# A change to a kernel

A Trainium2 kernel in raw Bass. Each change is traced through the code before it is run; then its result is given, and at the end why.

## The inputs

From the reference program:

~~~python
D_MODEL = 1024
BATCH = 1
SEQ = 512
DEPTH = 1
HEAD_DIM = 128
HEADS_PER_GROUP = 4
DILATION_GROUPS = ((128, 1), (512, 4), (2048, 16))
N_GROUPS = 3
ATT_WIDTH = HEADS_PER_GROUP * HEAD_DIM
QKV_WIDTH = N_GROUPS * ATT_WIDTH
BAND_BLOCK = 128
LRU_WIDTH = D_MODEL
LRU_BLOCKS = 16
LRU_BLOCK_DIM = LRU_WIDTH // LRU_BLOCKS
CONV_WIDTH = 4
LRU_C = 8.0
N_BRANCHES = 2
NORM_EPS = 1e-6
NEG_INF = -1e30
SPLIT_SIZES = (QKV_WIDTH, QKV_WIDTH, QKV_WIDTH, ATT_WIDTH, LRU_WIDTH, LRU_WIDTH, N_BRANCHES * D_MODEL)
IN_WIDTH = 3 * QKV_WIDTH + ATT_WIDTH + 2 * LRU_WIDTH + N_BRANCHES * D_MODEL
DEPTH_2 = 2
HEAD_DIM_2 = 64
GM_GROUPS = 4
GM_CHUNK = 128
GM_WIDTH = GM_GROUPS * HEAD_DIM_2
DA_HEADS = 4
DA_QK_DIM = HEAD_DIM_2 // 2
DA_V_DIM = HEAD_DIM_2
DA_QK_WIDTH = DA_HEADS * 2 * DA_QK_DIM
DA_WIDTH = DA_HEADS * DA_V_DIM
NSA_HEADS = 8
NSA_KV_GROUPS = 2
NSA_WIDTH = NSA_HEADS * HEAD_DIM_2
NSA_KV_WIDTH = NSA_KV_GROUPS * HEAD_DIM_2
CMP_LEN = 32
CMP_STRIDE = 16
SLC_LEN = 64
def setup_inputs(seed=0):
    out = dict(first_inputs(seed))
    for name, value in second_inputs(seed + 1).items():
        if name != "x":
            out[name + "_2"] = value
    return out
def setup_inputs(seed=0):
    import zlib
    import numpy as np
    out = dict(_drawn_inputs(seed))
    spreads = {}
    factors = {'b_mod': 4.075,
     'g_pre': 3.17,
     'conv_b': 6.705,
     'b_rg': 64.0,
     'b_ig': 52.069,
     'g_post': 3.913,
     'gm_ln_g_2': 8.0,
     'gm_b_s_2': 2.962,
     'da_lambda_2': 8.0,
     'da_sub_g_2': 6.299,
     'nsa_cmp_pe_2': 48.731}
    for name, (base, spread) in spreads.items():
        noise = np.random.default_rng([zlib.crc32(name.encode()), seed]).standard_normal(out[name].shape)
        drawn = base * np.exp(spread * noise) if base else spread * noise
        out[name] = __import__('jax').numpy.asarray(drawn.astype(out[name].dtype))
    for name, factor in factors.items():
        out[name] = (out[name] * factor).astype(out[name].dtype)
    return out
~~~

## The kernel

This version passes the check below. Parts that the changes do not touch are left out, as marked.

~~~python
import math
import numpy as np
import concourse.bass as bass
from concourse import mybir
F32 = mybir.dt.float32
F32R = mybir.dt.float32r
ALU = mybir.AluOpType
ACT = mybir.ActivationFunctionType
AX = mybir.AxisListType.X
NEG = -1.0e30
BIG = 3.0e38
EPS = 1e-6
# ... lines 13 to 15 left out
FULL, H0, H1 = slice(0, 512), slice(0, 256), slice(256, 512)
# ... lines 17 to 68 left out
    def up(self, key, by=1):
        self.n += by
        self.new[key] = self.n
        return self.sem, by
# ... lines 73 to 76 left out
class Eng(Sig):
# ... lines 78 to 80 left out
    def up(self, key, lets=None):
        if lets is not None:
            self.let[lets] = (self.name, key)
        return super().up(key)
    def wait_ge(self, sig, key):
        v = sig.value(key)
        if v > self.seen.get(sig.name, 0):
            self.e.wait_ge(sig.sem, v)
            self.seen[sig.name] = v
# ... lines 90 to 96 left out
        before, self.held[i], self.at[key] = self.held[i], key, i
# ... lines 98 to 103 left out
def weight_units():
    u = {}
    W = ("w_in", 0)
    def add(name, w, c0, n, k0=0, nk=NK, kind="split"):
        u[name] = ([((w, c0, n, k0, nk), 0, n)], nk, n, kind)
# ... lines 109 to 115 left out
    for jp in range(2):
        for jj in range(2):
            j = jp * 2 + jj
            for g in range(3):
                u["qk", j, g] = ([((W, o + g * 512 + j * 128, 128, 0, NK), 128 * w, 128) for w, o in enumerate((O_Q, O_K))],
# ... lines 121 to 132 left out
    for l in range(2):
        W = ("w_in_2", l)
        for i in range(2):
            st = ("f", l, i)
            wg, wu, wd = (("ffn_" + n, l, i) for n in ("w_gate_2", "w_up_2", "w_down_2"))
            for g, (f0, nf) in enumerate(GROUPS):
# ... lines 139 to 161 left out
            for o, rows in (("o1", O1_ROWS), ("o2", O2_ROWS)):
                for hf in range(2):
                    u[o, l, hf] = ([((("w_out_2", l), hf * 512, 512, r, 1), 0, 512, k) for k, r in enumerate(rows)], 4, 512,
# ... lines 165 to 203 left out
NSA_ITEMS = [(c, b, br) for c in range(4) for b in (3, 0, 2, 1) for br in range(2)]
ALL = (0, 1, 2, 3, 4, 5, 6, 7)
B_DENSE, B_AUX = (0, 1, 2, 3), (4, 5, 6, 7)
# ... lines 207 to 213 left out
def build(nc, A, out, old):
    new = {}
    pe, act, dve, pool, sp = (Eng(nc, e, n, old, new) for e, n in (
# ... lines 217 to 219 left out
    def sig(name):
        return Sig(nc, name, old, new)
# ... lines 222 to 293 left out
    ks, kw = here("ks", 1024), here("kw", 1024)
# ... lines 295 to 327 left out
    index = {n: i for i, n in enumerate(names)}
    split = [i for i, n in enumerate(names) if units[n][3] != "raw"]
# ... lines 330 to 333 left out
    for n_, i in enumerate(i for i in split if i not in extra and i not in place_of):
# ... lines 335 to 339 left out
    raw_in = [sig(f"raw{i}_in") for i in range(2)]
    w_hi, w_lo = sig("w_hi"), sig("w_lo")
    unit_end = new.setdefault("unit_end", {})
    upto = {"sp": 0, "act": 0, "dve": 0}
    def wview(w, c0, n, k0, nk):
# ... lines 345 to 347 left out
        return a.rearrange("(c p) n -> p c n", p=128)[:, k0:k0 + nk, c0:c0 + n]
# ... lines 349 to 360 left out
    def sp_raw(limit):
        while upto["sp"] <= min(limit, len(names) - 1):
            i = upto["sp"]
            parts, nk, n, kind = units[names[i]]
            if i >= 2:
                if i - 2 in place_of:
                    sp.wait_ge(w_lo, (i - 2, halves(i - 2) - 1))
                else:
                    sp.wait_ge(pe, unit_end[names[i - 2], 0])
            for part, o0, w, *at_k in parts:
                k0, k1 = (at_k[0], at_k[0] + part[4]) if at_k else (0, nk)
                nc.sync.dma_start(view(raw[i % 2], nk, n)[:, k0:k1, o0:o0 + w], wview(*part)).then_inc(
                    *raw_in[i % 2].up(i, 16))
            upto["sp"] += 1
# ... lines 375 to 429 left out
    def dense(name, fills, u, m0, src, nk, ready=None, rows=range(NK), cols=FULL, hook=None):
        hi, lo = src
        for j, k in enumerate(rows[:nk]):
            if ready:
                ready(k)
            for i, (key, t) in enumerate(fills):
# ... lines 436 to 443 left out
    def natural(name, key, t, u, tb2, hook=None):
        for i in range(2):
            sl = slice((tb2 * 2 + i) * 128, (tb2 * 2 + i) * 128 + 128)
# ... lines 447 to 464 left out
    ada = [(st, j) + job for st in ("b", ("f", 0, 0), ("f", 0, 1), ("f", 1, 0)) for j, job in enumerate(plan[st])]
    ada_no = {(st, j): n for n, (st, j, *_) in enumerate(ada)}
    ada_end = {st: ada_no[st, len(plan[st]) - 1] if plan[st] else None for st in plan}
    side_in = [sig(f"side{i}_in") for i in range(3)]
# ... lines 469 to 481 left out
    def sp_ada(n):
# ... lines 483 to 485 left out
        if same:
            sp.wait_ge(dve, ("acc", same[-1]))
# ... lines 488 to 623 left out
    ld_res, ld_v = [sig(f"res{i}_in") for i in range(2)], [sig(f"vec{g}_in") for g in range(len(groups))]
    ld_x, ld_mw = [sig(f"x{i}_in") for i in range(4)], [[sig(f"mw{q}{a}_in") for a in range(2)] for q in range(4)]
    ld_wg = sig("gates_in")
# ... lines 627 to 636 left out
    def sp_start():
# ... lines 638 to 648 left out
        sp.wait_ge(pool, "wg0")
# ... lines 650 to 741 left out
    def dve_start():
# ... lines 743 to 776 left out
        for i, u in enumerate(upad):
# ... lines 778 to 854 left out
    def pe_gates_of(c):
        br, bi = bank(("br", c), B_AUX), bank(("bi", c), B_AUX)
        pe.wait_ge(ld_wg, 0)
        pe.wait_ge(dve, ("conv", c))
        nc.tensor.matmul(br[:, :], wrg[:, c * 128:c * 128 + 128], uc[c % 4][:, :], start=True, stop=True).then_inc(
            *pe.up(("br", c)))
# ... lines 861 to 867 left out
    def act_gates_of(p):
# ... lines 869 to 875 left out
        for c in (2 * p, 2 * p + 1):
            act.wait_ge(pe, ("br", c))
            if c >= 4:
                act.wait_ge(dve, ("scan", c - 4))
            nc.scalar.activation(la[c % 4][:, :], ps.of(("br", c))[:, :], use(ACT.Tanh), scale=0.5,
                                 bias=half_b[:, c:c + 1]).then_inc(*act.up(("r", c), lets=("br", c)))
# ... lines 882 to 946 left out
    def pe_recurrent():
        fills = {p: [(("U", c), bank(("U", c), B_DENSE)) for c in (2 * p, 2 * p + 1)] for p in range(2)}
        us = {}
        def part(p, q):
            if p not in us:
                us[p] = unit(("U", p))
            for k in (2 * q, 2 * q + 1):
                pe.wait_ge(dve, ("h", "b1", k))
                for i, (key, t) in enumerate(fills[p]):
# ... lines 956 to 988 left out
        for s, name in enumerate(B_UNITS):
# ... lines 990 to 999 left out
    def pe_b_ada(s, ring):
        for n, when in enumerate(B_WHEN):
            if when + 2 == s:
                pe_ada(n, ring)
    def dve_b_mod(s):
        for n, when in enumerate(B_WHEN):
            if when + 3 == s:
                dve_mod(n)
    def dve_b_ada(s):
        for n, when in enumerate(B_WHEN):
            if when == s:
                dve_ada(n)
    def sp_b_ada(s):
        for n, when in enumerate(B_WHEN):
            if when == s + 1:
                if n == 0:
                    sp.wait_ge(dve, ("a", "b", 7))
                if n == 8:
                    sp.wait_ge(pe, ended(("pb", 3)))
# ... lines 1019 to 1061 left out
    def dve_recurrent():
# ... lines 1063 to 1091 left out
        for s, name in enumerate(B_UNITS):
# ... lines 1093 to 1103 left out
    def sp_recurrent():
        for name in LRU_UNITS[1:]:
            sp_raw(index[name] + 2)
        for s, name in enumerate(B_UNITS):
# ... lines 1108 to 1112 left out
    ld_gm = sig("gm_in")
    ATT_ORDER = [(j, b, n0) for j in range(4) for b, n0, _ in ATT_PARTS]
    ATT_NO = {p: i for i, p in enumerate(ATT_ORDER)}
# ... lines 1116 to 1129 left out
    def pe_att(j):
# ... lines 1131 to 1140 left out
        def values(b, n0, n1):
# ... lines 1142 to 1145 left out
            for i, (g, kb, _) in enumerate(blocks(b)[n0:n1]):
# ... lines 1147 to 1154 left out
        before = None
        for b, n0, n1 in ATT_PARTS:
            t = bank(("at", j, b, n0), A_TR)
            pe.wait_ge(act, ("ae", j, b))
            for i, (_, _, off) in enumerate(blocks(b)[n0:n1]):
# ... lines 1160 to 1250 left out
        before = None
# ... lines 1252 to 1390 left out
    def sp_attention():
        sp.wait_ge(dve, ("acc", 6))
# ... lines 1393 to 1539 left out
    def ffn_units(st):
        n = 0
        for g, (f0, nf) in enumerate(GROUPS):
# ... lines 1543 to 1549 left out
    def pe_ffn(st):
        first = ada_no.get((st, 0), 0)
        for n, name in ffn_units(st):
# ... lines 1553 to 1561 left out
            else:
                _, _, g, q = name
                nf = GROUPS[g][1]
                if g == 2 and q == 2:
                    us = [("d", st, g, q_) for q_ in (2, 2, 3, 3)]
                    us = [(n_, unit(n_)) for n_ in us]
                    pe_tail(st, after(st), [(n_, u, i % 2 * 128) for i, (n_, u) in enumerate(us)], nf, range(nf))
# ... lines 1569 to 1593 left out
                for f in (name[2], name[2] + 1):
                    act.wait_ge(pe, ("g", st, f))
                    if f >= 4:
                        act.wait_ge(dve, ("a", st, f - 4))
                    nc.scalar.activation(tmp[f % 4][:, :], ps.of(("g", st, f))[:, :], use(ACT.Silu)).then_inc(
                        *act.up(("silu", st, f), lets=("g", st, f)))
            elif name[0] == "u":
                for f in (name[2], name[2] + 1):
                    g = min(f // 8, 2)
                    if g:
                        act.wait_ge(pe, ("d", st, g - 1, 7))
                    act_split((st, f), f - GROUPS[g][0], tmp[f % 4][:, :], ("mul", st, f))
            elif name[2] == 2:
                q = name[3]
                if q == 0 and plan[st]:
                    act.wait_ge(pe, ("ada", ada_end[st]))
                if q < 2:
                    for c in (2 * q, 2 * q + 1):
                        act_square(after(st), c, 2, ("x", "d", st, 2, c))
                elif q == 2:
                    act_tail(st, after(st))
    def dve_mu(st, k):
        l = st[1]
        md = mod[1 + l]
        nc.vector.scalar_tensor_tensor(mu, md[:, (k + 1) * 8:(k + 2) * 8], 1.0, V(f"norm_g{l}", k // 3 * 8, 8), ALU.add,
                                       ALU.mult).then_inc(*dve.up(("mu", st)))
        dve.wait_ge(dve, PREV)
    def tail_gain(st):
        return None if st is None else hg if st[0] == "f" else mod[1 + st[1]][:, 40:48]
    def dve_ffn(st):
        _, l, i = st
        md = mod[1 + l]
        k, b4 = 6 * i, before(st)
        add = md[:, k * 8:k * 8 + 8]
        first = ada_no.get((st, 0), 0)
        dve.wait_ge(dve, PREV)
        dve_mu(st, k)
        dve_to_h(st, add, b4, tail_gain(b4))
        nc.vector.tensor_scalar(hg, md[:, (k + 2) * 8:(k + 3) * 8], 0.5, None, ALU.mult).then_inc(*dve.up(("hg_", st)))
        for n, name in ffn_units(st):
            if n == 0:
                if b4 is None:
                    dve_x(1, {})
                dve_modulate(st, 1, mu, add, None, rs2 if b4 is None else rstd)
            if name[2:] != (2, 3):
                dve_w(name)
            if n < len(plan[st]):
                dve_ada(first + n)
            if name[0] == "u":
                for f in (name[2], name[2] + 1):
                    t = tmp[f % 4][:, :]
                    dve.wait_ge(pe, ("u", st, f))
                    dve.wait_ge(act, ("silu", st, f))
                    nc.vector.tensor_tensor(t, t, ps.of(("u", st, f))[:, :], ALU.mult).then_inc(
                        *dve.up(("mul", st, f), lets=("u", st, f)))
                    dve_split((st, f), f - GROUPS[min(f // 8, 2)][0], t)
            elif name[0] == "d":
                _, _, g, q = name
                if g == 2 and q == 2:
                    dve_tail(st, after(st), hg)
                elif (g, q) != (2, 3):
                    for c in (2 * q, 2 * q + 1):
                        dve_xup(st, ("d", st, g, c), c, 2, hg)
                        if g == 2 and c > 1:
                            dve_nacc(after(st), c - 1, 2)
                    if g == 2 and q == 1:
                        dve_nacc(after(st), 3, 2)
            if 0 <= n - 3 < len(plan[st]):
                dve_mod(first + n - 3)
    def sp_ffn(st):
        first, b4 = ada_no.get((st, 0), 0), before(st)
        for n, name in ffn_units(st):
            sp_raw(index[name] + 2)
            for j in ([0, 1] if n == 0 else [n + 1]):
                if j < len(plan[st]):
                    if j == 0:
                        if b4 is None:
                            sp.wait_ge(pe, ("wo", 7, 1))
                        elif b4[0] == "m":
                            sp.wait_ge(pe, ended(("o2", b4[1], 1)))
# ... lines 1674 to 1679 stand in the diff
        return tmp[p % 2 * 2], tmp[p % 2 * 2 + 1]
    def rope_where(l, p):
        if p < 4:
            t = cst["R32"], dat[:, 0:512], dat[:, 512:1024]
        else:
            t = cst["R64"], NC_, NS_
        every = slice(0, 128)
        if p < 2:
            d = [(every, dq[:, p * 512:p * 512 + 512])]
        elif p < 4:
            d = [(every, dk[:, (p - 2) * 512:(p - 2) * 512 + 512])]
# ... lines 1691 to 1699 stand in the diff
        if p >= 2:
            act.wait_ge(dve, ("rd", l, p - 2))
        nc.scalar.activation(pair(p)[0][:, :], ps.of(key)[:, :], ACT.Copy).then_inc(*act.up(("rq", l, p), lets=key))
    def pe_rope(l, p):
        t = bank(("rr", l, p), M_ROPE)
        pe.wait_ge(act, ("rq", l, p))
        nc.tensor.matmul(t[:, :], rope_where(l, p)[0][0], pair(p)[0][:, :], start=True, stop=True).then_inc(
            *pe.up(("rr", l, p)))
    def dve_rope(l, p):
        (_, cos, sin), dsts = rope_where(l, p)
        q0, q1 = pair(p)
        dve.wait_ge(ld_da if p < 4 else ld_l2, l)
        dve.wait_ge(act, ("rq", l, p))
        nc.vector.tensor_tensor(q1[:, :], q0[:, :], cos, ALU.mult).then_inc(*dve.up(("rc", l, p)))
        dve.wait_ge(pe, ("rr", l, p))
        dve.wait_ge(dve, PREV)
        nc.vector.tensor_tensor(q0[:, :], ps.of(("rr", l, p))[:, :], sin, ALU.mult).then_inc(
            *dve.up(("rs", l, p), lets=("rr", l, p)))
        dve.wait_ge(dve, PREV)
        for i, (r, d) in enumerate(dsts):
            nc.vector.tensor_tensor(d, q0[r, :], q1[r, :], ALU.add).then_inc(
                *dve.up(("rd", l, p) if i == len(dsts) - 1 else ("rd", l, p, i)))
    DSC, NSC = 32.0 ** -0.5, 0.125
    def pe_da(l):
        od = [None]
        def step(s):
            if s < 16:
                c, b, par = DA_ITEMS[s]
                w = (b + 1) * 128
                for m in range(2):
                    t = bank(("ds", l, s, m), M_SC)
                    pe.wait_ge(dve, ("rd", l, 3))
                    r = slice((par * 2 + m) * 32, (par * 2 + m) * 32 + 32)
                    nc.tensor.matmul(t[:, 0:w], dq[r, c * 512 + b * 128:c * 512 + b * 128 + 128],
                                     dk[r, c * 512:c * 512 + w], start=True, stop=True).then_inc(*pe.up(("ds", l, s, m)))
            n = s - 5
            if 0 <= n < 16 and n % 2 == 0:
                c, b, _ = DA_ITEMS[n]
                if n % 8 == 0:
                    od[0] = bank(("od", l, c), M_OD)
                for par in range(2):
                    pe.wait_ge(*da_copier(l, n + par))
                pe.wait_ge(act, ("dvn", l, 1))
                pe.wait_ge(dve, ("dvn", l, 0))
                for i in range(b + 1):
                    for par in range(2):
                        hd = c * 2 + par
                        m = nc.tensor.matmul(od[0][par * 64:par * 64 + 64, b * 128:b * 128 + 128],
                                             dvn[:, i * 256 + hd * 64:i * 256 + hd * 64 + 64],
                                             da_P[(n + par) % 4][:, i * 128:i * 128 + 128], start=i == 0, stop=i == b)
                m.then_inc(*pe.up(("dav", l, n + 1)))
            n = s - 3
            if 0 <= n < 16:
                c, b, par = DA_ITEMS[n]
                t = bank(("dt", l, n), M_TR)
                pe.wait_ge(dve, ("dc", l, n))
                for i in range(b + 1):
                    m = turn(t[:, i * 128:i * 128 + 128], E5[2 * n % 7][:, i * 128:i * 128 + 128])
                m.then_inc(*pe.up(("dt", l, n)))
            if s in (12, 20):
                c = s // 20
                t = bank(("db", l, c), M_SC[1:] if c else M_ROPE)
                pe.wait_ge(act, ("dsq", l, c))
                nc.tensor.matmul(t[:, :], cst["bones"], nacc[:, :], start=True, stop=True).then_inc(*pe.up(("db", l, c)))
        for s in range(22):
            step(s)
            yield
    da_P = tmp[4:7] + exs[:1]
    def da_copier(l, n):
        return (act if n % 2 == 0 else dve), ("dp", l, n)
    def da_copy(e, l, n):
        if not 0 <= n < 16 or da_copier(l, n)[0] is not e:
            return
        w = (DA_ITEMS[n][1] + 1) * 128
        e.wait_ge(pe, ("dt", l, n))
        if n >= 4:
            e.wait_ge(pe, ("dav", l, (n - 4) // 2 * 2 + 1))
        src, pt = ps.of(("dt", l, n))[:, 0:w], da_P[n % 4][:, 0:w]
        if e is act:
            nc.scalar.activation(pt, src, ACT.Copy).then_inc(*act.up(("dp", l, n), lets=("dt", l, n)))
# ... lines 1780 to 1906 left out
        t = bank(("ht", l, m), N_TR if m else M_ROPE)
        pe.wait_ge(dve, ("h5", l, m))
        for hc in range(2):
            i = turn(t[:, hc * 64:hc * 64 + 64], gmb[0:64, hc * 128:hc * 128 + 128])
        i.then_inc(*pe.up(("ht", l, m)))
    def act_hidden_turn(l, m):
        act.wait_ge(pe, ("ht", l, m))
        nc.scalar.activation(hid[m][:, :], ps.of(("ht", l, m))[:, 0:128], ACT.Copy).then_inc(
            *act.up(("hid", l, m), lets=("ht", l, m)))
    def pe_kc(l):
        t = bank(("hk", l), M_ROPE)
        pe.wait_ge(ld_w2, l)
        pe.wait_ge(act, ("hid", l, 0))
        for half in range(2):
            for hc in range(2):
                i = nc.tensor.matmul(t[half * 64:half * 64 + 64, 0:64], w2_of(0)[:, hc, :], hid[0][:, hc * 64:hc * 64 + 64],
                                     start=hc == 0, stop=hc == 1)
        i.then_inc(*pe.up(("hk", l)))
    def act_kc(l):
        act.wait_ge(pe, ("hk", l))
        nc.scalar.activation(lamt[:, 0:64], ps.of(("hk", l))[:, 0:64], ACT.Copy).then_inc(*act.up(("ka", l), lets=("hk", l)))
    def pe_kc_turn(l):
        t = bank(("kr", l), M_ROPE)
        pe.wait_ge(act, ("ka", l))
        nc.tensor.matmul(t[:, 0:64], cst["R64"], lamt[:, 0:64], start=True, stop=True).then_inc(*pe.up(("kr", l)))
    def dve_kc(l):
        def g2(a):
            return a.rearrange("p (g c) -> p g c", g=2)
        ka, kb, kc = lamt[:, 0:64], lamt[:, 64:128], lamt[:, 128:192]
        cb, sb2 = (t.unsqueeze(1).to_broadcast((128, 2, 32)) for t in (CC, CS))
        dve.wait_ge(ld_l2, l)
        dve.wait_ge(act, ("ka", l))
        nc.vector.tensor_tensor(g2(kb), g2(ka), cb, ALU.mult).then_inc(*dve.up(("kb", l)))
        dve.wait_ge(pe, ("kr", l))
        nc.vector.tensor_tensor(g2(kc), g2(ps.of(("kr", l))[:, 0:64]), sb2, ALU.mult).then_inc(
            *dve.up(("kcs", l), lets=("kr", l)))
        dve.wait_ge(dve, PREV)
        dve.wait_ge(pool, ("zn", l))
        for par in range(2):
            r = slice(par * 64, par * 64 + 64)
            nc.vector.tensor_tensor(kcz[r, par * 64:par * 64 + 64], lamt[r, 64:128], lamt[r, 128:192], ALU.add).then_inc(
                *dve.up(("kc", l, par)))
    def pe_vc(l):
        t = bank(("hv", l), N_AUX)
        pe.wait_ge(ld_w2, l)
        pe.wait_ge(act, ("hid", l, 1))
        for g in range(2):
            for hc in range(2):
                for q in range(4):
                    i = nc.tensor.matmul(t[q * 32:q * 32 + 32, g * 64:g * 64 + 64],
                                         hid[1][:, hc * 64 + g * 32:hc * 64 + g * 32 + 32], w2_of(1)[:, hc, :],
                                         start=hc == 0, stop=hc == 1)
        i.then_inc(*pe.up(("hv", l)))
    def dve_vc(l):
        at4 = (128, 2, 4, 64)
        dve.wait_ge(pe, ("hv", l))
        nc.vector.tensor_tensor(VB[:, :].rearrange("p (g q d) -> p g q d", g=2, q=4),
                                ps.of(("hv", l))[:, 0:128].rearrange("p (g d) -> p g d", g=2).unsqueeze(2).to_broadcast(at4),
                                cst["quad"].unsqueeze(1).unsqueeze(3).to_broadcast(at4), ALU.mult).then_inc(
                                    *dve.up(("vb", l), lets=("hv", l)))
    def pe_gates(l):
        t = bank(("gt", l), M_ROPE)
        pe.wait_ge(act, ("ng", l))
        for tb in range(4):
            m = turn(t[:, tb * 128:tb * 128 + 128], pair(10)[0][:, tb * 128:tb * 128 + 128])
        m.then_inc(*pe.up(("gt", l)))
    def nsa_E(s, par):
        return (E5[0:6] + exs)[2 * (s % 4) + par]
    def nsa_P(s, par):
        return tmp[3 + 2 * (s % 2) + par]
    EC = E5[6]
    def pe_nsa(l):
        oc = {}
        def compressed(c, start):
            g = c // 2
            pe.wait_ge(dve, ("vb", l))
            pe.wait_ge(act, ("pc", l, 3))
            return nc.tensor.matmul(oc[c][:, :], VB[:, c * 128:c * 128 + 128], pcT[:, g * 512:g * 512 + 512],
                                    start=start, stop=True, skip_group_check=not start)
        def scores(s):
# ... lines 1987 to 1997 stand in the diff
            for par in range(2):
                t = bank(("nt", l, n, par), N_TR)
                pe.wait_ge(dve, ("nn", l, n, par))
                for i in range(b + 1):
                    m = turn(t[:, i * 128:i * 128 + 128], nsa_E(n, par)[:, i * 128:i * 128 + 128])
                m.then_inc(*pe.up(("nt", l, n, par)))
        def values(n):
            c, b, br = NSA_ITEMS[n]
            g = c // 2
            if n % 8 == 0:
                oc[c] = bank(("oc", l, c), N_OC[c % 2:c % 2 + 1])
                if c:
                    compressed(c, True)
                else:
                    nc.tensor.matmul(oc[c][:, :], cst["C"][:, 0:128], cst["C"], start=True, stop=True)
            for par in range(2):
                pe.wait_ge(*nsa_copier(l, n, par))
            pe.wait_ge(dve, ("vsw", l, 0))
            pe.wait_ge(act, ("vsw", l, 1))
            for i in range(b + 1):
                v = vsw[:, i * 256 + br * 128 + g * 64:i * 256 + br * 128 + g * 64 + 64]
                for par in range(2):
                    m = nc.tensor.matmul(oc[c][par * 64:par * 64 + 64, b * 128:b * 128 + 128], v,
                                         nsa_P(n, par)[:, i * 128:i * 128 + 128], start=False, stop=i == b,
                                         skip_group_check=True)
            m.then_inc(*pe.up(("nv", l, n)))
        for s in range(36):
            if s < 32:
                scores(s)
            if 0 <= s - 3 < 32:
                turns(s - 3)
            if 0 <= s - 4:
                values(s - 4)
            if s == 2:
                pe_hidden_turn(l, 1)
            if s in (3, 5, 7, 9):
                b = (s - 3) // 2
                t = bank(("ct", l, b), N_TR)
                pe.wait_ge(dve, ("cn", l, b))
                for g in range(2):
                    m = turn(t[:, g * 128:g * 128 + 128], EC[:, g * 128:g * 128 + 128])
                m.then_inc(*pe.up(("ct", l, b)))
            if s in (1, 3, 5, 7):
                b = s // 2
                t = bank(("cs", l, b), N_AUX)
                pe.wait_ge(dve, ("kc", l, 1))
                for c in range(4):
                    kz = kcz[:, :].rearrange("p (a g c) -> p a g c", a=2, g=2)[:, :, c // 2, :]
                    m = nc.tensor.matmul(t[:, c * 64:c * 64 + 64].rearrange("p (a c) -> p a c", a=2),
                                         nq[:, c * 512 + b * 128:c * 512 + b * 128 + 128], kz, start=True, stop=True)
                m.then_inc(*pe.up(("cs", l, b)))
            if s == 4:
                pe_vc(l)
            if s == 5:
                t = bank(("wt", l), N_TR)
                pe.wait_ge(pool, ("tril", l, 3))
                for g in range(4):
                    m = turn(t[:, g * 128:g * 128 + 128], tmp[2][:, g * 128:g * 128 + 128])
                m.then_inc(*pe.up(("wt", l)))
            if s == 6:
                t = bank(("bs", l), N_TR)
                pe.wait_ge(ld_bs, l)
                for g in range(4):
                    m = nc.tensor.matmul(t[g % 2 * 64:g % 2 * 64 + 64, g // 2 * 128:g // 2 * 128 + 128], ones[0:1, 0:64],
                                         tmp[0][0:1, g * 128:g * 128 + 128], start=True, stop=True)
                m.then_inc(*pe.up(("bs", l)))
            if s == 11:
                compressed(0, False).then_inc(*pe.up(("oc", l, 0)))
            if s in (14, 16):
                c = s // 16
                bo = bank(("bo", l, c), N_OC[0:1])
                pe.wait_ge(act, ("wt", l))
                for tb in range(4):
                    tb2, i = tb // 2, tb % 2
                    pe.wait_ge(dve, ("gm", l, tb2))
                    for g in (2 * c, 2 * c + 1):
                        m = nc.tensor.matmul(bo[g % 2 * 64:g % 2 * 64 + 64, tb * 128:tb * 128 + 128],
                                             tmp[1 + tb2][:, i * 256 + g * 64:i * 256 + g * 64 + 64],
                                             wsT[:, g * 128:g * 128 + 128], start=True, stop=True)
                m.then_inc(*pe.up(("bo", l, c)))
# ... lines 2078 to 2080 left out
    def nsa_copy(e, l, n):
        if not 0 <= n < 32:
            return
        par = 1 if e is act else 0
# ... lines 2085 to 2089 left out
        if e is act:
            act.wait_ge(dve, ("rd", l, 9))
# ... lines 2092 to 2097 left out
    def dve_nsa(l):
        g4 = gates[:, :].rearrange("p (t h r) -> p t h r", t=4, r=3)
        e3 = EC[:, 0:256].rearrange("p (h c) -> p h c", h=8)
        def smallest(s):
            c, b, br = NSA_ITEMS[s]
# ... lines 2103 to 2111 left out
        def norm(n):
            c, b, br = NSA_ITEMS[n]
            w = (b + 1) * 128
            for par in range(2):
                st, q = sts[2 * (n % 8) + par], b * 24 + (2 * c + par) * 3 + 1 + br
# ... lines 2117 to 2203 left out
    def act_nsa(l):
        for s in range(36):
            if s < 32:
                c, b, br = NSA_ITEMS[s]
# ... lines 2208 to 2349 left out
    def act_mixer(l):
# ... lines 2351 to 2388 left out
        act.wait_ge(dve, ("rd", l, 8))
# ... lines 2390 to 2409 left out
        for m in range(2):
# ... lines 2411 to 2413 left out
            act.wait_ge(dve, ("rd", l, 9))
# ... lines 2415 to 2481 left out
        steps(3)
        dve_w(("nq", l, 1), 2, 0)
        steps(1)
        dve_rope(l, 6)
        dve_w(("nq", l, 1), 2)
        steps(1)
        dve_rope(l, 7)
        dve_hidden(l, 0)
        gx1 = dve_gx(l, 1)
        for _ in range(3):
            steps(1)
            next(gx1)
        dve_hidden_silu(l, 0)
        dve_w(("kk", l), 2, 0)
        steps(1)
        for _ in gx1:
            pass
        dve_rope(l, 8)
        dve_w(("kk", l), 2)
        steps(1)
        dve_rope(l, 9)
        steps(2)
        dve_w(("ng", l), 2)
        steps(1)
        dve.wait_ge(act, ("gte", l))
        nc.vector.tensor_scalar(gates[:, :], gates[:, :], 1.0, None, ALU.add).then_inc(*dve.up(("gates1", l)))
        dve.wait_ge(dve, PREV)
        nc.vector.reciprocal(gates[:, :], gates[:, :]).then_inc(*dve.up(("gates", l)))
        steps(2)
        dve_nat("vv", l, vsw)
        dve_w(("vv", l))
        for _ in da:
            pass
        dve_kc(l)
        nsa = dve_nsa(l)
        for name in (("gv", l), ("gu", l)):
            next(nsa)
            dve_w(name, 1, 0)
            next(nsa)
            dve_w(name)
            for _ in range(6):
                next(nsa)
        for c in range(NK):
            for _ in range(2):
                next(nsa)
            if c % 4 < 2:
                dve_w(("o1", l, c // 4), 1, c % 4)
            dve_xup(st, ("o1", l, c), c, 2, gain)
        dve_w(("o2", l, 0))
        for _ in nsa:
            pass
        dve_w(("o2", l, 1))
        nxt = after(st)
        for c in range(4):
            dve_xup(st, ("o2", l, c), c, 2, gain)
            if c > 1:
                dve_nacc(nxt, c - 1, 2)
        dve_nacc(nxt, 3, 2)
        dve_tail(st, nxt, gain)
    def pool_mixer(l):
        b4 = ("f", l, 0)
        if plan[b4]:
            pool.wait_ge(dve, ("acc", ada_end[b4]))
        nc.gpsimd.memset(kcz[:, :], 0.0).then_inc(*pool.up(("zn", l)))
        pool.wait_ge(ld_ws, l)
        w4 = tmp[2][:, :].rearrange("p (g s) -> p g s", g=4)
        for g in range(4):
            nc.gpsimd.tensor_tensor(w4[:, g, :], w4[:, g, :], cst["tril"], ALU.mult).then_inc(*pool.up(("tril", l, g)))
    def sp_mixer(l):
        b4 = ("f", l, 0)
        sp_raw(index["dq", l] + 2)
        sp.wait_ge(pe, ("t", b4, 7, 1))
        nc.sync.dma_start(dat[:, :], A["k_da"]).then_inc(*ld_da.up(l, 16))
        if plan[b4]:
            sp.wait_ge(dve, ("acc", ada_end[b4]))
        nc.sync.dma_start(lamt[:, 0:128], A["da_lambda_2"][l:l + 1].rearrange("o a b -> o (a b)").to_broadcast(
            (128, 128))).then_inc(*ld_lam.up(l, 16))
        nc.sync.dma_start(l2t[:, :], A["k_l2"]).then_inc(*ld_l2.up(l, 16))
        for m in range(2):
            nc.sync.dma_start(w2_of(m), A["nsa_cmp_w2_2"][l, m].rearrange("(c p) n -> p c n", p=128)).then_inc(
# ... lines 2562 to 2567 stand in the diff
        for n in names[index["vv", l]:index["o2", l, 1] + 1]:
            sp_raw(index[n] + 2)
    outs = [sig(f"out{i}") for i in range(8)]
    def pe_end():
        pe_sums("end", 1)
        for tb in range(4):
            for hf in range(2):
                key = ("out", tb, hf)
                t = bank(key, F_DENSE)
                for c in range(4):
                    pe.wait_ge(dve, ("fin", tb // 2, hf * 4 + c))
                    m = turn(t[:, c * 128:c * 128 + 128], x[:, hf * 4 + c, tb * 128:tb * 128 + 128])
                m.then_inc(*pe.up(key))
    def act_end():
        b4 = ("f", 1, 1)
        act_rstd("end", 0, ("nrm", "end", 0), ("nrm", "end", 0))
        for c in TAIL:
            act_square("end", c, 1, ("x", "t", b4, c, 1))
        act_rstd("end", 1, ("nrm", "end", 1), ("nrm", "end", 1))
        for tb in range(4):
            for hf in range(0 if tb < 2 else 1, 2):
                key = ("out", tb, hf)
                act.wait_ge(pe, key)
                nc.scalar.activation(end_slot(2 * tb + hf)[:, :], ps.of(key)[:, :], ACT.Copy).then_inc(
                    *act.up(key, lets=key))
    def end_slot(i):
        return E5[i] if i < 7 else tmp[6]
    def dve_end():
        second = dve_second("end", ("f", 1, 1), hg)
        for hv in range(2):
            cols = COLS[hv]
            dve.wait_ge(dve, PREV)
            dve.wait_ge(act, ("rstd", "end", hv))
            for c in range(NK):
                nc.vector.scalar_tensor_tensor(x[:, c, cols], x[:, c, cols], V("final_g", c, 1), rstd[:, cols], ALU.mult,
                                               ALU.mult).then_inc(*dve.up(("fin", hv, c)))
                if hv == 0:
                    for f in second.get(c, ()):
                        f()
        for tb in (2, 3):
            key = ("out", tb, 0)
            dve.wait_ge(pe, key)
            nc.vector.tensor_copy(end_slot(2 * tb)[:, :], ps.of(key)[:, :]).then_inc(*dve.up(key, lets=key))
    def sp_end():
        for tb in range(4):
            for hf in range(2):
                i = tb * 2 + hf
                sp.wait_ge(act if hf or tb < 2 else dve, ("out", tb, hf))
                nc.sync.dma_start(out[0, tb * 128:tb * 128 + 128, hf * 512:hf * 512 + 512], end_slot(i)[:, :]).then_inc(
                    *outs[i].up(0, 16))
        for o_ in outs:
            sp.wait_ge(o_, 0)
    def pe_program():
        pe_start()
        pe_recurrent()
        pe_attention()
        pe_out()
        for l in range(2):
            pe_ffn(("f", l, 0))
            pe_mixer(l)
            pe_ffn(("f", l, 1))
        pe_end()
    def act_program():
        act_start()
        act_recurrent()
        act_attention()
        act_out()
        for l in range(2):
            act_ffn(("f", l, 0))
            act_mixer(l)
            act_ffn(("f", l, 1))
        act_end()
    def dve_program():
        dve_start()
        dve_recurrent()
        dve_attention()
        dve_out()
        for l in range(2):
            dve_ffn(("f", l, 0))
            dve_mixer(l)
# ... lines 2648 to 2690 left out
~~~

## The check

Each version is built for the chip and then run in the instruction-level simulator with its race detector on. The run must end, and the outputs must be finite and agree with the reference within bounds. A version can fail by a data race, a semaphore race, a deadlock, NaN or inf, wrong values, a read of memory that it has not written, or a refusal by the build. The simulator fills memory that was never written with NaN and refuses most reads of bytes that still belong to an earlier tile. The race detector takes semaphore waits and drains, with what follows from them, as order. Queue order serves between TensorE's matmuls and transposes, except in the row-tile case below; on another engine it does not order a compute instruction's write after an earlier compute instruction's read, whatever the distance. It also counts as data races, when nothing orders them, two engines on one PSUM bank and 32-partition quadrant, reads included; two matmuls from different row tiles of one tiling mode into one bank and quadrant; and two Pool instructions in which different Q7 cores both read or both write the same 16 partitions, the cores being counted from each operand's start partition. A wait on an engine's compute instruction covers its earlier compute instructions. Most reads of SBUF or PSUM bytes last written under another tensor's name are refused, padding included.

## Change 1, to the kernel above

~~~diff
--- before.py
+++ after.py
@@ -1674,6 +1674,7 @@
                     sp_ada(first + j)
     ld_da, ld_l2, ld_lam, ld_w2 = sig("da_in"), sig("l2_in"), sig("lam_in"), sig("w2_in")
     ld_ws, ld_bs = sig("ws_in"), sig("bs_in")
+    cross_in = [sig(f"cross{i}_in") for i in range(2)]
     PAIR = {("dq", 0): 0, ("dq", 1): 1, ("dk", 0): 2, ("dk", 1): 3, ("n0", 0): 4, ("n0", 1): 5, ("n1", 0): 6,
             ("n1", 1): 7, ("kk", 0): 8, ("kk", 1): 9, ("ng", 0): 10}
     def pair(p):
@@ -1691,9 +1692,7 @@
         elif p < 8:
             d = [(every, nq[:, (p - 4) * 512:(p - 4) * 512 + 512])]
         else:
-            kd = (ks, kw)[p - 8]
-            d = [(slice(g * 64, g * 64 + 64), kd[par * 64:par * 64 + 64, g * 512:g * 512 + 512])
-                 for g in range(2) for par in range(2)]
+            d = [(every, (ks, kw)[p - 8][:, 0:512])]
         return t, d
     def act_rope(l, key, p):
         act.wait_ge(pe, key)
@@ -1987,11 +1986,13 @@
             c, b, br = NSA_ITEMS[s]
             w, g = (b + 1) * 128, c // 2
             pe.wait_ge(dve, ("rd", l, 9))
+            pe.wait_ge(cross_in[br], l)
             t = [bank(("ns", l, s, par), N_SC) for par in range(2)]
             for par in range(2):
                 r = slice(par * 64, par * 64 + 64)
+                k0 = (g ^ par) * 512
                 nc.tensor.matmul(t[par][:, 0:w], nq[r, c * 512 + b * 128:c * 512 + b * 128 + 128],
-                                 (ks, kw)[br][r, g * 512:g * 512 + w], start=True, stop=True).then_inc(
+                                 (ks, kw)[br][r, k0:k0 + w], start=True, stop=True).then_inc(
                                      *pe.up(("ns", l, s, par)))
         def turns(n):
             b = NSA_ITEMS[n][1]
@@ -2562,6 +2563,11 @@
                 *ld_w2.up(l, 16))
         for n in names[index["dk", l]:index["vv", l]]:
             sp_raw(index[n] + 2)
+        for n, kd in enumerate((ks, kw)):
+            sp.wait_ge(dve, ("rd", l, 8 + n))
+            for par in range(2):
+                r, o = slice(par * 64, par * 64 + 64), slice(64 - par * 64, 128 - par * 64)
+                nc.sync.dma_start(kd[r, 512:1024], kd[o, 0:512]).then_inc(*cross_in[n].up(l, 16))
         sp.wait_ge(dve, ("gates", l))
         nc.sync.dma_start(tmp[2][:, :], A["gm_w_s_2"][l].rearrange("g t s -> t g s")).then_inc(*ld_ws.up(l, 16))
         nc.sync.dma_start(tmp[0][0:1, 0:512], A["gm_b_s_2"][l:l + 1].rearrange("o g t -> o (g t)")).then_inc(*ld_bs.up(l, 16))
~~~

### Trace

1. The diff, hunk by hunk.
   - Hunk 1 adds two semaphores, `cross0_in` and `cross1_in`, held in `cross_in`.
   - Hunk 2 changes the rope destinations for p = 8 and 9. Four 64-row adds into both column halves of `ks`/`kw` become one 128-row add into columns 0:512.
   - Hunk 3 adds `pe.wait_ge(cross_in[br], l)` in `scores` and reads the keys at `k0 = (g ^ par) * 512`.
   - Hunk 4 adds, in `sp_mixer`, two SBUF-to-SBUF DMAs per tensor that fill columns 512:1024.

2. Contents before the change. `kd[par*64:par*64+64, g*512:g*512+512]` received rows `g*64..g*64+63` of the rope result. Rows of half `par` at column block g therefore held group g, and `scores` read block g.

3. Contents after the change. Columns 0:512 hold the rope result as it stands: rows 0:64 are group 0 and rows 64:128 are group 1.
   - For par = 0, the DMA has `r = 0:64` and `o = 64:128`, so rows 0:64 at 512:1024 get group 1.
   - For par = 1, `r = 64:128` and `o = 0:64`, so rows 64:128 at 512:1024 get group 0.
   - In general, half `par` has group `par` at column 0 and group `1-par` at column 512.

4. Does `k0` choose the right block?
   - g=0, par=0 gives 0, which is group 0. g=0, par=1 gives 512, which is group 0 in rows 64:128.
   - g=1, par=0 gives 512, which is group 1. g=1, par=1 gives 0, which is group 1.
   - Item s=0 is c=0, b=3, br=0: w = 512, reads 0:512 and 512:1024.
   - A middle item with c=2, b=0 has w = 128 and reads 512:640 and 0:128.
   - The last item, s=31, is c=3, b=1, br=1: w = 256, reads `kw` at 512:768 and 0:256.
   - All lie inside 1024 columns. Values agree.

5. Legality of the new rope add. `d, q0[r, :], q1[r, :]` with `r = slice(0,128)` is [128,512] for all three, and both SBUF inputs start at partition 0. The Trainium skill's page on VectorE warns of two SBUF inputs in different quadrants; here the quadrants agree. With one destination, `i == len(dsts) - 1` holds at i = 0, so the key `("rd", l, p)` is still raised. The removed adds at i = 0..2 raised `("rd", l, p, i)`, which no printed line awaits.

6. Does the DMA read finished data? `sp.wait_ge(dve, ("rd", l, 8 + n))` precedes each pair, and the single add writes all of 0:512. Reads cover 0:512 and writes cover 512:1024, so the two DMAs of a pair overlap neither each other nor their sources. Written and read bytes carry the same tensor name.

7. Legality of the DMA. Dim 0 is 64 consecutive partitions and the inner run is 512 contiguous elements on both sides. Source and destination have one dtype, being the same tensor. Could that dtype be `F32R`? The Trainium skill says that a float32r destination always casts, and casting needs the GpSimd queue, whereas this goes out on `nc.sync`.
   The body of `here` is left out, so the dtype is not printed. What is printed: `tmp[2]`, `tmp[0]` and `lamt` are filled by `nc.sync.dma_start` straight from `A[...]`, and `tmp[0]` and `lamt` are also plain matmul operands against `cst["R32"]` or `cst["R64"]`. Working matmul data outside the hi/lo split weights is thus handled without F32R in the visible lines. Nothing printed makes `ks` F32R, but this remains an open risk.

8. Semaphore values. Each `cross_in[n].up(l, 16)` runs twice per layer under one key; `self.new[key] = self.n` keeps the later total. For l=0 the key is 32, for l=1 it is 64. The Trainium skill's DMA page warns that two DMAs in flight on one semaphore can satisfy a wait for the first alone. Here the wait is for the full 32, which needs both to complete. For 64, all four must complete. No partial value is awaited.

9. Can layer 1's increments disturb layer 0's wait? SP issues them after DVE's `("rd", 1, 8)`, which follows DVE's layer-0 work. That work includes `dve_xup` on the output units and consumption of the NSA results, downstream of PE's scores. The layer-0 wait has long passed.

10. Write after read in layer 1. The DVE add rewrites `ks[:, 0:512]`, which the layer-0 DMA read. PE waited on that DMA before `scores`, DVE depends on later PE work, and so the chain is DMA, PE, DVE. The layer-1 DMA write over 512:1024 likewise follows layer-0 PE reads through `rd`. If `here` lays `ks` over an older tensor, the former DVE writes to 512:1024 stood at the same point in the DVE stream; SP's wait inherits what DVE had ordered there.

11. Does the new SP wait block SP too long? Before it, `sp_raw(index[n] + 2)` for names up to the one before `vv` issues loads up to index `vv`+1, so the `kk` weights needed by `rd` 8 and 9 are already issued. After it, SP waited on `("gates", l)` anyway, and in `dve_mixer` `dve_rope(l, 8)` and `dve_rope(l, 9)` both come before `gates`. SP's remaining stall is therefore no longer than before.

12. Can PE wait on something that SP cannot reach? `scores(0)` needs `cross_in[0]`, behind the load of index `vv`+1, whose slot needs unit `vv`-1 consumed. The body of `pe_mixer` is left out. DVE handles `ng` and `vv` before its first `next(nsa)`, which supports those PE units standing ahead of `pe_nsa`. No cycle shows in the printed lines.

13. Matmul operands. `nq[r, ...]` and `(ks, kw)[br][r, ...]` still share partition range `r`; tiles `t[par]`, banks and row tiles are unchanged. No new PSUM conflict arises.

14. Weighing. The layout algebra agrees, and the riskiest new access is PE's read of 512:1024, closed by `pe.wait_ge(cross_in[br], l)` at 32 and 64. The residual risks are the unprinted dtype of `ks`/`kw` (a build refusal) and, less, the unprinted PE order. The forecast is that the version passes.

Verdict before the run: it passes the check (chance of passing: 87 in 100).

### Result

The version passed the check. It also gave the right result on a Trainium2 chip.

## Why change 1 passed

A near version failed with a semaphore race:

~~~text
SemaphoreRace: PE (I-6467) waits for semaphore $139 cross_in >= 32, which can be met by SP (I-24554) (incremented it to 16), SP (I-24555) (incremented it to 32) and also by SP (I-24557) (incremented it to 48), SP (I-24558) (incremented it to 64): on hardware the wait may pass after either.
~~~

From that version to this one:

~~~diff
--- before.py
+++ after.py
@@ -1675,5 +1675,5 @@
     ld_da, ld_l2, ld_lam, ld_w2 = sig("da_in"), sig("l2_in"), sig("lam_in"), sig("w2_in")
     ld_ws, ld_bs = sig("ws_in"), sig("bs_in")
-    cross_in = sig("cross_in")
+    cross_in = [sig(f"cross{i}_in") for i in range(2)]
     PAIR = {("dq", 0): 0, ("dq", 1): 1, ("dk", 0): 2, ("dk", 1): 3, ("n0", 0): 4, ("n0", 1): 5, ("n1", 0): 6,
             ("n1", 1): 7, ("kk", 0): 8, ("kk", 1): 9, ("ng", 0): 10}
@@ -1987,5 +1987,5 @@
             w, g = (b + 1) * 128, c // 2
             pe.wait_ge(dve, ("rd", l, 9))
-            pe.wait_ge(cross_in, (l, br))
+            pe.wait_ge(cross_in[br], l)
             t = [bank(("ns", l, s, par), N_SC) for par in range(2)]
             for par in range(2):
@@ -2568,5 +2568,5 @@
             for par in range(2):
                 r, o = slice(par * 64, par * 64 + 64), slice(64 - par * 64, 128 - par * 64)
-                nc.sync.dma_start(kd[r, 512:1024], kd[o, 0:512]).then_inc(*cross_in.up((l, n), 16))
+                nc.sync.dma_start(kd[r, 512:1024], kd[o, 0:512]).then_inc(*cross_in[n].up(l, 16))
         sp.wait_ge(dve, ("gates", l))
         nc.sync.dma_start(tmp[2][:, :], A["gm_w_s_2"][l].rearrange("g t s -> t g s")).then_inc(*ld_ws.up(l, 16))
~~~

The easiest place to break is PE's wait before it reads columns 512:1024. SP issues two DMAs for `ks` and two for `kw`, and nothing makes the `kw` pair wait for the `ks` pair to land.

The near version counted all four on one semaphore: in layer 0 `ks` ended at 32 and `kw` at 64. Its message says that PE's wait for 32 can be met by the DMAs that raise the count to 16 and 32, and also by those that raise it to 48 and 64. Increments of the `kw` pair could therefore stand in for a `ks` DMA still in flight.

The Trainium skill's DMA page states the rule: DMAs in flight on one semaphore can fill a count before the earlier data has landed.

Here `cross_in = [sig(f"cross{i}_in") for i in range(2)]` separates the tensors, and `cross_in[n].up(l, 16)` matches `pe.wait_ge(cross_in[br], l)`. Each layer adds 2 × 16 to each semaphore and PE waits for the whole total, 32 and then 64, so sharing within a pair is harmless. Layer 1's increments come behind `sp.wait_ge(dve, ("rd", l, 8 + n))`, after DVE's layer-0 work that used PE's results.

The block choice `(g ^ par) * 512` matches the copied halves.

The trace in hindsight. The forecast was right. Step 8 decided it: both DMAs of a pair must finish for 32, and all four on that semaphore over two layers for 64. Step 9 adds why layer 1 cannot feed layer 0's wait. 

Step 8 credits the full total but does not say that the split by tensor is what makes 32 a full total; the near version shows that.

Step 7 rested on the left-out body of `here`, step 10 partly on it, and step 12 on the left-out body of `pe_mixer`. The pass settles the doubts about a build refusal over dtype and about a cycle between SP and PE. The chip run also gave the right result.

To carry over. When a change adds several DMAs that can be in flight together, check that every awaited semaphore value is the full total of all increments then possible on that semaphore; buffers to be awaited before that total is reached need semaphores of their own, or later DMAs that are made to wait for the earlier ones to land.
